# A change to a kernel

A Trainium2 kernel in Tile. Each change is traced through the code before it is run; then its result is given, and at the end why.

## The inputs

From the reference program:

~~~python
D_MODEL = 1024
BATCH = 1
SEQ = 1024
DEPTH = 1
GRID_W = 64
HEAD_DIM = 64
D_MIX = D_MODEL
C_WIDTH = D_MIX // 4
A_WIDTH = ((D_MIX - C_WIDTH) // 2 // HEAD_DIM) * HEAD_DIM
B_WIDTH = D_MIX - C_WIDTH - A_WIDTH
A_HEADS = A_WIDTH // HEAD_DIM
B_HEADS = B_WIDTH // HEAD_DIM
NA_KH = 8
NA_KW = 16
POOL_WINDOWS = (2, 4, 8, 16)
N_POOL_GROUPS = 4
POOL_CH = C_WIDTH // N_POOL_GROUPS
R_W = 32
R_A = 32
R_G = 64
DECAY_SCALE = math.exp(-0.5)
GN_EPS = 64e-5
IN_WIDTH = 3 * A_WIDTH + 3 * B_WIDTH + R_W + R_A + R_G + C_WIDTH
N_GROUPS = 4
EXPERTS_PER_GROUP = 8
N_EXPERTS = N_GROUPS * EXPERTS_PER_GROUP
TOP_K = 2
D_EXPERT = 512
MOE_BLOCK = 128
ALPHA = (2 * DEPTH) ** 0.25
BETA = (8 * DEPTH) ** -0.25
LN_EPS = 1e-5
NEG_INF = -1e30
kernel_name = "hybrid_natten_rwkv7_pool_hmoe_encoder"
~~~

The reference program's inputs, by name, type and shape:

~~~text
x: float32 [1, 1024, 1024]
c: float32 [1, 1024]
w_mod: float32 [1, 1024, 6144]
b_mod: float32 [1, 6144]
w_in: float32 [1, 1024, 2688]
na_rpb: float32 [1, 6, 15, 31]
rw_conv: float32 [1, 3, 1152]
rw_w0: float32 [1, 2, 384]
rw_w_up: float32 [1, 2, 32, 384]
rw_a0: float32 [1, 2, 384]
rw_a_up: float32 [1, 2, 32, 384]
rw_g_up: float32 [1, 64, 384]
rw_k_k: float32 [1, 384]
rw_k_a: float32 [1, 384]
rw_r_k: float32 [1, 6, 64]
rw_gn_gain: float32 [1, 384]
rw_gn_bias: float32 [1, 384]
pool_w: float32 [1, 4, 64, 64]
pool_scale: float32 [1, 256]
w_out: float32 [1, 1024, 1024]
ln1_gain: float32 [1, 1024]
ln1_bias: float32 [1, 1024]
ln2_gain: float32 [1, 1024]
ln2_bias: float32 [1, 1024]
moe_w_group: float32 [1, 1024, 4]
moe_b_group: float32 [1, 4]
moe_w_expert: float32 [1, 1024, 32]
moe_b_expert: float32 [1, 32]
moe_w_gate: float32 [1, 32, 1024, 512]
moe_w_up: float32 [1, 32, 1024, 512]
moe_w_down: float32 [1, 32, 512, 1024]
~~~

## The kernel

This version passes the check below. Parts that the changes do not touch are left out, as marked.

~~~python
import itertools
import math
from contextlib import ExitStack, nullcontext
import numpy as np
import concourse.bass as bass
import concourse.tile as tile
from concourse import mybir
F32 = mybir.dt.float32
F32R = mybir.dt.float32r
I32 = mybir.dt.int32
AF = mybir.ActivationFunctionType
OP = mybir.AluOpType
AX = mybir.AxisListType
PSUM = bass.MemoryType.PSUM
DRAM = bass.MemoryType.DRAM
D = 1024
S = 1024
# ... lines 18 to 24 left out
NB, NPRE, NX, NY, NP = 3, 3, 2, 2, 50
# ... lines 26 to 28 left out
def _consts():
# ... lines 30 to 91 left out
    add("ecol", np.stack([p, 4 * p, np.where(p < NPRE, p, 0), p >= NPRE, p == 0], axis=1))
    add("m3", np.broadcast_to((128 * np.arange(8)[:, None] + np.array([0, 32, 64])).reshape(1, 24), (128, 24)))
    add("before", np.broadcast_to(2 * np.arange(1, 16) + (3 - NPRE), (128, 15)))
# ... lines 95 to 107 left out
class Builder:
# ... lines 109 to 152 left out
    def load_w(self, wp, c0, to=None):
# ... lines 154 to 157 left out
        hi, lo = ((to or wp).tile([128, D], F32, name=n, bufs=3).bitcast(F32R).rearrange("p (k n) -> p k n", k=8)
# ... lines 159 to 180 left out
    def phase1(self):
# ... lines 182 to 185 left out
        self.wd = dt("wd", 2, 3, 128, 2, 1040)
# ... lines 187 to 189 left out
        with ExitStack() as ctx:
# ... lines 191 to 197 left out
            with pool("xs", 2, side="right") as xs:
# ... lines 199 to 209 left out
                for tt in range(8):
                    xt = (xs.tile([128, D], F32, name="xt", bufs=XTB) if tt < XTB else
                          wp.tile([128, D], F32, name=("w_h", "w_l")[tt % 2]))
# ... lines 213 to 343 left out
    def norm_rows(self, pool, src, sums, junk, dst, gain, bias, alone, out_sum):
        nc, n = self.nc, -1.0 / D
# ... lines 346 to 351 left out
        nc.scalar.activation(mv[:, 2:3], mv[:, 1:2], AF.Sqrt, bias=self.eps[:, 0:1], scale=1.0 / D)
# ... lines 353 to 382 left out
    def pool_branch(self, st, ps, g, h):
# ... lines 384 to 388 left out
        W = S + 16
        a = st.tile([128, W], F32, name="pa", bufs=1)
        b = st.tile([128, W], F32, name="pb", bufs=1)
        nc.vector.tensor_add(a[:, 1:W], h[:, 0:W - 1], h[:, 1:W])
        cur, other, lo, hi = a, b, 1, W
# ... lines 394 to 408 left out
        y = st.tile([128, W], F32, name="pa", bufs=1)[:, 0:S]
# ... lines 410 to 451 left out
    def lora(self, ps, lb):
        nc, C = self.nc, self.C
        for d in range(2):
# ... lines 455 to 462 left out
            for ct in range(3):
# ... lines 464 to 479 left out
                nc.sync.dma_start(self.wd[d, ct], wf)
# ... lines 481 to 490 left out
    def natten(self, hp, at, ps):
# ... lines 492 to 494 left out
        for h in range(2):
            src = bass.AP(tensor=self.rpbd.tensor, offset=self.rpbd.offset + (2 * hp + h) * 15 * 8192 + 63,
# ... lines 497 to 568 left out
    def rwkv_prep(self, hp, pp, ps, exact):
# ... lines 570 to 618 left out
        for d in range(2):
            incl = slice(1, 65) if d == 0 else slice(0, 64)
            excl = slice(0, 64) if d == 0 else slice(1, 65)
            for nh in range(2):
                ns = slice(512 * nh, 512 * nh + 512)
                wa = pp.tile([128, 2, 8, 65], F32, name="wa", bufs=2)
                nc.sync.dma_start(wa.rearrange("p a c j -> p a (c j)"), self.wd[d, hp][:, :, 520 * nh:520 * nh + 520])
# ... lines 626 to 684 left out
    def rwkv_solve(self, am, rp, first=False):
# ... lines 686 to 701 left out
        T = rp.tile([128, 32, 32], F32, name="T")
# ... lines 703 to 717 left out
    def rwkv_inverse(self, am, t, rp, tp, ps):
# ... lines 719 to 737 left out
        for g in range(4):
            lo, y1 = self.lo, self.y1
# ... lines 740 to 747 left out
            for h in range(2):
                for b in range(2):
                    nc.scalar.activation(y1[Q(h, b), :, Q(h, 1 - b)], py[Q(h, b), :, 0:32], AF.Copy, scale=-1.0)
            px = ps.tile([128, 4, 64], F32, name="g")
            for j in range(4):
                c = 4 * g + j
                nc.tensor.matmul(px[:, j], y1[:, j], te[:, c:c + 2].rearrange("p c s -> p (c s)"), start=True, stop=True)
# ... lines 755 to 758 left out
    def rwkv_scan(self, hp, am, tt, rp, ps, after, yp=None):
# ... lines 760 to 782 left out
        def direction(d):
            B, K = slice(64 * d, 64 * d + 64), slice(64 - 64 * d, 128 - 64 * d)
            at = lambda step: divmod(step if d == 0 else 15 - step, 4)
            def start(step):
                g, j = at(step)
# ... lines 788 to 790 left out
                for h in range(2):
                    nc.tensor.matmul(p[B, 0, H[h]], am[:, j, h, B], sv[:, j, H[h]], start=h == 0, stop=step == 0,
                                     skip_group_check=True)
                return p
            def output(step, p, S0):
                g, j = at(step)
# ... lines 797 to 814 left out
            for step in range(16):
                g, j = at(step)
                zr, sv, bt = group(d, g)
                if j == (2 if d == 0 else 1) and step < 12:
# ... lines 819 to 825 left out
                if S0 is not None and step < 15:
# ... lines 827 to 837 left out
                last = step, p, S0
                if step == 15:
# ... lines 840 to 842 left out
                pn = start(step + 1)
                yield
                sn = self.sn[d][step % 2]
# ... lines 846 to 852 left out
                yield "step"
            output(*last)
        def run():
# ... lines 856 to 858 left out
            while live:
                ends = 0
                for it in list(live):
# ... lines 862 to 865 left out
                    ends += got == "step"
# ... lines 867 to 904 left out
    def phase3_weights(self, p3, wp, mk):
        nc, I = self.nc, self.I
        self.wo = []
        for k in range(8):
            w = mk.tile([128, D], F32, name=("m_l", "m_h")[k % 2])
            r = 128 * (0, 1, 2, 3, 4, 6, 7, 5)[k]
            nc.sync.dma_start(w, I["w_out"][0, r:r + 128, :])
            self.wo.append(self.split(wp, w, [128, D], f"wo{k}", 1, (nc.gpsimd, nc.vector)[WOE[k]]))
        self.rows = p3.tile([128, 3, D], F32, name="rows")
        nc.sync.dma_start(self.rows[:, 2], self.rows_d[2])
        for i, nm in enumerate(("ln1_gain", "ln1_bias")):
            nc.sync.dma_start(self.rows[:, i], I[nm][0:1, :].to_broadcast([128, D]))
# ... lines 917 to 922 left out
    def phase3(self, p3, wo, mk, ps):
        nc, tc, I, C = self.nc, self.tc, self.I, self.C
        rows = self.rows
        with ExitStack() as ctx:
# ... lines 927 to 935 left out
            row1 = wk.tile([128, D], F32, name="row1", bufs=1)
            g1 = wk.tile([128, D], F32, name="g1", bufs=1)
            def load(tt):
                ts = slice(128 * tt, 128 * tt + 128)
                m = mk.tile([128, 7, 128], F32, name="m", bufs=MB)
                got = nc.sync.dma_start(m, self.mixd[:, :, ts].rearrange("k p t -> p k t")).ins
                t = wk.tile([128, D], F32, name="t", bufs=4)
                nc.sync.dma_start(t, I["x"][0, ts, :])
                if tt == 0:
                    nc.sync.dma_start(g1, self.rows_d[0])
                    nc.sync.dma_start(row1, self.rows_d[1])
                return m, t, got
            loaded = [load(tt) for tt in range(LA)]
            alone = lambda tt: tt >= ALONE
            def project(tt):
                if tt + LA < 8:
                    loaded.append(load(tt + LA))
                m, t, got = loaded[tt]
                mh, ml = (mk.tile([128, D], F32, name=n).bitcast(F32R).rearrange("p (k t) -> p k t", k=8)
# ... lines 955 to 976 left out
            def norms(tt, x1, sm, cum):
                ts = slice(128 * tt, 128 * tt + 128)
                u = wk.tile([128, D], F32, name="u", bufs=3)
# ... lines 980 to 1013 left out
    def route_tile(self, tt, pl, cum, wk, ps):
# ... lines 1015 to 1065 left out
        if cum is not None:
            new = tile(32, "cum")
            V.tensor_add(new, cum, A)
            return new
        return A
    def router(self, tc):
        nc, I = self.nc, self.I
        self.rtc = tc
        with ExitStack() as ctx:
            p = ctx.enter_context(tc.tile_pool(name="rt", bufs=1))
            ps = ctx.enter_context(tc.tile_pool(name="psr", bufs=2, space=PSUM))
            self.expert_load(2, (self.wg[2], self.wu[2], self.wd[2]), range(3))
            self.route(p, ps)
    def route(self, p, ps):
# ... lines 1080 to 1091 left out
        low = p.tile([1, NPRE], I32, name="low")
        for x in range(NPRE):
# ... lines 1094 to 1106 left out
        V.scalar_tensor_tensor(nB, C["kbase"], NPRE - 0.5, nB, op0=OP.is_gt, op1=OP.mult)
# ... lines 1108 to 1110 left out
        V.tensor_scalar(tot[:, 1:2], tot[:, 1:2], float(NPRE - 1), None, op0=OP.add)
# ... lines 1112 to 1116 left out
        V.tensor_scalar(col(5), col(3), 2.0, float(3 - NPRE) + 4096.0, op0=OP.mult, op1=OP.add)
# ... lines 1118 to 1142 left out
        V.tensor_scalar(w[E, 0:15], C["before"][E], col(1), None, op0=OP.is_le)
# ... lines 1144 to 1147 left out
        V.scalar_tensor_tensor(col(2), col(1), float(NPRE), col(2), op0=OP.add, op1=OP.add)
# ... lines 1149 to 1181 left out
        w3, ty, ex = T(24), T(8), T(8)
        V.tensor_scalar(w3[E], C["m3"][E], cnt[E, 32:33], None, op0=OP.is_lt)
        V.tensor_reduce(ty[E], w3[E].rearrange("p (a b) -> p a b", b=3), axis=AX.X, op=OP.add)
        V.tensor_scalar(ex[E], ty[E], 1.0, None, op0=OP.min)
        V.scalar_tensor_tensor(ty[E], ex[E], ec(1), ty[E], op0=OP.mult, op1=OP.add)
# ... lines 1187 to 1195 left out
        V.tensor_tensor(cl[:, 0:NPRE], cl[:, 0:NPRE], low, op=OP.max)
# ... lines 1197 to 1199 left out
        new = p.tile([1, NP], I32, name="new")
        V.tensor_tensor(new[:, 0:NP - NB], ce[:, NB:NP], ce[:, 0:NP - NB], op=OP.not_equal)
        V.tensor_tensor(cl[:, NB:NP], cl[:, NB:NP], new[:, 0:NP - NB], op=OP.mult)
# ... lines 1203 to 1222 left out
    def mixer(self, ctx, tc):
# ... lines 1224 to 1229 left out
        with pool("ps2", space=PSUM) as ps0:
            with ExitStack() as left:
# ... lines 1232 to 1234 left out
                with pool("ri", side="right") as ri, pool("at", side="right") as at:
                    self.lo = ri.tile([128, 4, 128], F32, name="lo")
                    self.y1 = ri.tile([128, 4, 128], F32, name="y1")
                    self.sn = [[rp.tile([128, 128], F32, name=f"sn{d}{i}") for i in range(2)] for d in range(2)]
                    for t in [self.lo, self.y1] + self.sn[0] + self.sn[1]:
# ... lines 1240 to 1262 left out
    def plan(self, am, ri, rp, ps, bank, fill):
# ... lines 1264 to 1277 left out
        for hp in range(3):
            y, scan = then
            for i, _ in enumerate(scan):
                if hp and i == OUT:
                    self.rwkv_out(*old, rp, ps, ri)
# ... lines 1283 to 1298 left out
            if hp < 2:
                old = hp, y
# ... lines 1301 to 1303 left out
    def experts(self):
# ... lines 1305 to 1308 left out
        wg, wu, wd = self.wg, self.wu, self.wd
        idx, code, ident, xg = self.idx, self.code, self.C["ident"], self.xg
        y = sb("m_y", [128, NY, D])
        o = _CONST_COLS["bdones"][0]
        assert _CONST_COLS["iota128"][0] - o >= D + 160
        g2, ls = self.cst[:, o:o + D], self.cst[:, o + D:o + D + 160].rearrange("p (t n) -> p t n", t=8)
# ... lines 1315 to 1318 left out
        of = [w[:, i] for w in (wd[0], wd[1]) for i in range(4)]
# ... lines 1320 to 1324 left out
        junk = wd[2][:, 0]
# ... lines 1326 to 1328 left out
        py = [pt(f"m_py{i}") for i in range(2)]
        sems = {}
        names = ["T0", "T1", "xh", "xl", "hH", "lH", "hD", "lD", "fH", "fD", "hl", "fin", "sil", "h", "ht", "hs", "y0", "y1", "e0", "e1", "late", "g2", "o"]
        names += [f"l{i}" for i in range(8)] + ["x1a", "x1b", "tail_pe", "tail_act", "tail_dve"]
        names += [f"{w}{b}" for w in "GUD" for b in range(NB)]
# ... lines 1334 to 1336 left out
        sem = sems.__getitem__
        W = [I["moe_w_gate"][0], I["moe_w_up"][0], I["moe_w_down"][0]]
# ... lines 1339 to 1354 left out
        def go_on(e, g, new, end, step):
            if g + 1 < SURE:
                step(g + 1)
            elif g + 1 == NP:
                end()
            else:
                with e.If(new == 0):
                    end()
                with e.If(new > 0):
                    step(g + 1)
        def pipeline(e, rows, head, down, turn):
            def step(g, old, c):
                new = size(e, g + 1) if g + 1 < NP else None
                by_size(e, c, lambda t: head(g, t))
                if new is not None:
                    by_size(e, new, lambda t: rows(g + 1, t))
                if g and down:
                    by_size(e, old, lambda t: down(g - 1, t))
                if turn:
                    by_size(e, c, lambda t: turn(g, t))
                go_on(e, g, new, lambda: down and by_size(e, c, lambda t: down(g, t)), lambda k: step(k, c, new))
            c = size(e, 0)
            by_size(e, c, lambda t: rows(0, t))
            step(0, None, c)
        def wait(e, name, v):
            if v > 0:
                e.wait_ge(sem(name), v)
        def part(g, H, k):
            b, r = g % NB, (k if H else 8 + k) % RING
            return (wgu[b][:, :, k] if H else wd[b][:, k].rearrange("p (i n) -> p i n", i=2)), rh[:, r], rl[:, r]
        def free(e, g, H, k, end):
            if H and k >= RING:
                wait(e, "fH", 8 * g + k - RING + 1)
            elif H:
                wait(e, "fH", 8 * g - 1 + min(k, 1))
                if k < 2:
                    wait(e, "fD", 3 * (g - 2) + k + 2)
                else:
                    wait(e, "y1", g - 1)
            elif k == 3:
                wait(e, "fD", 3 * g + 1)
            else:
                wait(e, "fH", 8 * g + 8 if end else 8 * g + 14 + k)
                if end:
                    wait(e, "y1", g)
        def slices(e, g, c, which, end=False):
            if which is None:
                return
            with e.If(c == 3):
                for H, k in which:
                    w, hi, lo = part(g, H, k)
                    n = 8 * g + k + 1 if H else 4 * g + k + 1
                    x = "H" if H else "D"
                    if e is self.act:
                        if k == 0:
                            for y in "GU" if H else "D":
                                e.wait_ge(sem(f"{y}{g % NB}"), 16 * (g // NB + 1))
                        free(e, g, H, k, end)
                        e.copy(hi, w).then_inc(sem("h" + x), 1)
                    else:
                        e.wait_ge(sem("h" + x), n)
                        e.tensor_sub(lo, w, hi.bitcast(F32)).then_inc(sem("l" + x), 1)
        def split_pipeline(e, rows, head, out, turn):
            H = lambda *ks: [(1, k) for k in ks]
            Dn = lambda *ks: [(0, k) for k in ks]
            def step(g, old, c):
                new = size(e, g + 1) if g + 1 < NP else None
                slices(e, g, c, H(3, 4, 5, 6, 7))
                if g:
                    slices(e, g - 1, old, Dn(0, 1, 2))
                by_size(e, c, lambda t: head(g, t))
                if new is not None:
                    by_size(e, new, lambda t: rows(g + 1, t))
                if g:
                    slices(e, g - 1, old, Dn(3))
                if new is not None:
                    slices(e, g + 1, new, H(0, 1))
                if g and out:
                    by_size(e, old, lambda t: out(g - 1, t))
                if new is not None:
                    slices(e, g + 1, new, H(2))
                turn(g, c)
                def end():
                    slices(e, g, c, Dn(0, 1, 2, 3), True)
                    if out:
                        by_size(e, c, lambda t: out(g, t))
                go_on(e, g, new, end, lambda k: step(k, c, new))
            c = size(e, 0)
            by_size(e, c, lambda t: rows(0, t))
            slices(e, 0, c, H(0, 1, 2))
            step(0, None, c)
        tail = self.tail_plan(sem, yall, x1a, of, ls, gain, bias, [(pgu[0], pgu[1]), tuple(pT), tuple(py)], junk)
        with nc.Block() as blk:
            @blk.sync
            def _(e):
                sent = []
                def load(dst, src, name, n, on=None):
                    if len(sent) >= 2:
                        e.wait_ge(*sent[-2])
                    e.dma_start(dst, src, cond=on).then_inc(sem(name), 16)
                    sent.append((sem(name), 16 * n))
                def finish(g):
                    for x in sent[-3:]:
                        e.wait_ge(*x)
                    wait(e, "T1", g + 1)
                    for i, n in enumerate(("ln2_gain", "ln2_bias")):
                        e.dma_start(self.late[:, i], I[n][0:1, :].to_broadcast([128, D])).then_inc(sem("late"), 16)
                    wait(e, "fH", 8 * (g - (g - 2) % NB + 1))
                    for i, w in enumerate((wg[2], wu[2])):
                        e.dma_start(w.rearrange("p (t k) n -> p t (k n)", k=2),
                                    self.x1d[512 * i:512 * i + 512, :].rearrange("(t p) d -> p t d", p=128)
                                    ).then_inc(sem("x1" + "ab"[i]), 16)
                    for k in range(g - NY + 1, g + 1):
                        wait(e, f"sc{k % NY}", 16 * (k // NY + 1))
# ... lines 1469 to 1494 stand in the diff
                e.wait_ge(sem("o"), 128)
            @blk.gpsimd
            def _(e):
                off = lambda a: bass.IndirectOffsetOnAxis(ap=a, axis=0)
                c = []
                def gather(g, c):
                    by_size(e, c, lambda t: e.indirect_dma_start(
                        out=xg[0:t, g % NX], out_offset=None, in_=self.u2d, in_offset=off(idx[0:t, g:g + 1]),
                        bounds_check=S - 1, oob_is_err=False).then_inc(sem(f"xg{g % NX}"), 16))
                def rows_out(g, c):
                    def send(t):
                        e.wait_ge(sem("e0"), g + 1)
                        e.wait_ge(sem("e1"), g + 1)
                        e.indirect_dma_start(
                            out=self.ys_d, out_offset=off(idx[0:t, NP + g:NP + g + 1]), in_=y[0:t, g % NY], in_offset=None,
                            bounds_check=2 * S + NPRE - 1, oob_is_err=False).then_inc(sem(f"sc{g % NY}"), 16)
                    by_size(e, c, send)
                def landed(g):
                    wait(e, f"sc{g % NY}", 16 * (g // NY + 1))
                def refill(g, c):
                    wait(e, "T1", g - NX + 1)
                    gather(g, c)
                def step(g, c):
                    k = g + 1 + NX
                    if k < NP:
                        c = c + [size(e, k)]
                        if_any(e, c[-1], k, lambda: refill(k, c[-1]))
                    rows_out(g, c[0])
                    go_on(e, g, c[1] if g + 1 < NP else None, lambda: [landed(k) for k in range(g - NY + 1, g + 1)],
                          lambda k: step(k, c[1:]))
                for g in range(NX + 1):
                    c.append(size(e, g))
                    refill(g, c[g])
                step(0, c)
            @blk.tensor
            def _(e):
                mm = e.matmul
                def rows(g, t):
                    e.wait_ge(sem(f"xg{g % NX}"), 16 * (g // NX + 1))
                    for hf in range(2):
                        for j in range(4):
                            k = 4 * hf + j
                            i = e.transpose(pT[hf][:, t * j:t * j + t], xg[0:t, g % NX, k:D:8], ident[0:t, 0:t])
                        i.then_inc(sem(f"T{hf}"), 1)
                def parts(b, t):
                    return (((0, wu[b], 0), (64, wg[b], 0)) if t == 64 else
                            ((0, wu[b], 0), (32, wu[b], 256), (64, wg[b], 0), (96, wg[b], 256)))
                def passes(g, H, k, out, hi, lo, first, last, done):
                    _, wh, wl = part(g, H, k)
                    n, x = (8 * g + k + 1, "H") if H else (4 * g + k + 1, "D")
                    e.wait_ge(sem("h" + x), n)
                    for l in (hi, lo):
                        for i in range(2):
                            mm(out[i], l, wh[:, i], start=first and l is hi, stop=False)
                    e.wait_ge(sem("l" + x), n)
                    for i in range(2):
                        done(i, mm(out[i], hi, wl[:, i], start=False, stop=last))
                def head(g, t):
                    b, n = g % NB, g // NB + 1
                    e.wait_ge(sem("xh"), 2 * g + 2)
                    e.wait_ge(sem("xl"), 2 * g + 2)
                    if t == 128:
                        for k in range(8):
                            passes(g, 1, k, pgu, xTr[:, k], xTl[:, k], k == 0, k == 7,
                                   lambda i, m: m.then_inc(sem("fH"), 1) if i else None)
                    else:
                        e.wait_ge(sem(f"G{b}"), 16 * n)
                        e.wait_ge(sem(f"U{b}"), 16 * n)
                        n = 8 * t
                        for k in range(8):
                            for o, w, c in parts(b, t):
                                i = mm(pgu[0][o:o + t, 0:n], xT[:, k, 0:t], w[:, k, c:c + n], start=k == 0, stop=k == 7)
                        i.then_inc(sem("fH"), 8)
                def turn(g, t):
                    e.wait_ge(sem("h"), 2 * g + 2)
                    n, r = (512, 128) if t == 128 else (8 * t, 64)
                    for j in range(n // 128):
                        i = e.transpose(ph[:, r * j:r * j + r], h[0:r, 128 * j:128 * j + 128], ident[0:r, 0:r])
                    i.then_inc(sem("ht"), 1)
                def down(g, t):
                    b = g % NB
                    e.wait_ge(sem("hs"), g + 1)
                    wait(e, "e0", g)
                    wait(e, "e1", g)
# ... lines 1579 to 1588 left out
                    else:
                        e.wait_ge(sem(f"D{b}"), 16 * (g // NB + 1))
                        n = 8 * t
                        for a in range(64 // t):
                            for j in range(n // 128):
                                f = a * n // 128 + j
                                for o in range(0, 128, t):
                                    c = o // t * n
                                    i = mm(py[0][o:o + t, 0:n], hT[:, 64 * j + t * a:64 * j + t * a + t],
                                           wd[b][:, f, c:c + n], start=f == 0, stop=f == 3)
# ... lines 1599 to 1618 left out
            def out(e, g, t, q):
# ... lines 1620 to 1627 left out
                else:
# ... lines 1629 to 1632 left out
                    if q:
                        e.sem_inc(sem("lD"), 4)
                        e.sem_inc(sem("hl"), 1)
                i.then_inc(sem(f"e{q}"), 1)
            @blk.scalar
            def _(e):
                self.act = e
                def head(g, t):
# ... lines 1641 to 1645 left out
                    else:
                        e.activation(sil[0:64, 0:8 * t], pgu[0][64:128, 0:8 * t], AF.Silu).then_inc(sem("sil"), 2)
                        e.sem_inc(sem("hH"), 8)
                def turn(g, t):
# ... lines 1650 to 1652 left out
                    if t != 128:
                        e.sem_inc(sem("hD"), 4)
# ... lines 1655 to 1658 left out
            def _(e):
                def head(g, t):
# ... lines 1661 to 1665 left out
                    else:
# ... lines 1667 to 1669 left out
                        e.sem_inc(sem("lH"), 8)
# ... lines 1671 to 1675 left out
                e.sem_inc(sem("fin"), 1)
                tail(e, "dve")
        ctx.close()
    def tail_plan(self, sem, yall, x1a, of, ls, gain, bias, banks, junk):
# ... lines 1680 to 1684 left out
        dg, eps = self.wd[2][:, 2:4].rearrange("p a (j n) -> p (a j) n", n=128), self.leps
        gates = self.gtw.rearrange("p j t -> p (j t)")
        ident, alpha = self.C["ident"], self.wd[2][:, 1, 0:128]
        hs = [slice(0, 512), slice(512, D)]
# ... lines 1689 to 1710 left out
        def mean(tt):
            op("dve", "mean", tt, [("sum1", tt)], lambda e: e.tensor_scalar(
                col(tt, 12), col(tt, 0), col(tt, 1), -1.0 / D, op0=OP.add, op1=OP.mult))
# ... lines 1714 to 1719 left out
        def deviation(tt):
            op("act", "sq", tt, [("mean", tt)], lambda e: e.activation(junk, of[tt], AF.Square, bias=col(tt, 12),
                                                                      accum_out=col(tt, 13)))
            op("act", "sd", tt, [("sq", tt)], lambda e: e.activation(col(tt, 14), col(tt, 13), AF.Sqrt, bias=eps,
                                                                    scale=1.0 / D))
# ... lines 1725 to 1768 left out
def build(nc, I, out):
    dram = lambda n, shape, dt=F32: nc.dram_tensor(n, shape, dt, kind="Internal").ap()
    b = Builder(nc, I, out)
    b.x1d = dram("x1_s", (S, D))
    b.u2d = dram("u2_s", (S, D))
    b.ys_d = dram("ys_s", (2 * S + NPRE, D))
    b.rows_d = dram("rows_s", (4, 128, D))
# ... lines 1776 to 1786 left out
    with ExitStack() as ctx:
# ... lines 1788 to 1802 left out
        n -= NX * D + 3 * 512
        assert n >= 0
        b.xg = sbr("m_xg", [128, NX, D])
# ... lines 1806 to 1811 left out
        b.wg, b.wu, b.wd = zip(*[b.expert_views(w[:, 0:12288].rearrange("p (i n) -> p i n", i=3)) for w in ws])
# ... lines 1813 to 1820 left out
def kernel(**inputs):
# ... lines 1822 to 1825 left out
    for name in _INS + ["consts"]:
        a = _CONSTS if name == "consts" else np.ascontiguousarray(inputs[name])
        arrays[f"in_{name}_dram"] = a
        I[name] = nc.dram_tensor(f"in_{name}_dram", a.shape, mybir.dt.from_np(a.dtype), kind="ExternalInput").ap()
    out = nc.dram_tensor("out_0_dram", (1, S, D), F32, kind="ExternalOutput").ap()
# ... lines 1831 to 1833 left out
~~~

## The check

Each version is built for the chip and then run in the instruction-level simulator with its race detector on. The run must end, and the outputs must be finite and agree with the reference within bounds. A version can fail by a data race, a semaphore race, a deadlock, NaN or inf, wrong values, a read of memory that it has not written, or a refusal by the build. The simulator fills memory that was never written with NaN and refuses most reads of bytes that still belong to an earlier tile. Tile gives a tile its slot at its first write; tiles of one tag take their slots in the order in which the code first writes them, while other ready work may be reordered; a deadlock over slots is found when the kernel is built.

## Change 1, to the kernel above

~~~diff
--- before.py
+++ after.py
@@ -1469,26 +1469,39 @@
                     for tt in range(8):
                         e.dma_start(yall[tt], self.ys_d[256 * tt:256 * tt + 256, :].rearrange("(t j) n -> t j n", j=2)
                                     ).then_inc(sem(f"l{tt}"), 16)
-                def step(g):
+                def load_down(g, ex):
+                    if g < NPRE:
+                        e.sem_inc(sem(f"D{g}"), 16)
+                    else:
+                        wait(e, "y1", max(g - NB + 1, 0))
+                        load(wd[g % NB], W[2][bass.ds(ex[1], 1)].rearrange("o (j p) n -> p (o j) n", p=128),
+                             f"D{g % NB}", g // NB + 1, ex[0])
+                def step(g, old):
                     b, n = g % NB, g // NB + 1
                     new = size(e, g + 1) if SURE <= g + 1 < NP else None
+                    ex = None
                     if g < NPRE:
-                        for x in "GUD":
+                        for x in "GU":
                             e.sem_inc(sem(f"{x}{b}"), 16)
                     else:
                         on = e.snap(e.value_load(code[0:1, 2 * NP + g:2 * NP + g + 1], min_val=0, max_val=1)) > 0
                         ev = e.snap(e.value_load(code[0:1, NP + g:NP + g + 1], min_val=0, max_val=31))
+                        ex = on, ev
                         gu = lambda w: w[bass.ds(ev, 1)].rearrange("o (p k) n -> p (o k) n", k=8)
                         wait(e, "fH", 8 * max(g - NB + 1, 0))
                         load(wg[b], gu(W[0]), f"G{b}", n, on)
                         load(wu[b], gu(W[1]), f"U{b}", n, on)
-                        wait(e, "y1", max(g - NB + 1, 0))
-                        load(wd[b], W[2][bass.ds(ev, 1)].rearrange("o (j p) n -> p (o j) n", p=128), f"D{b}", n, on)
+                    if g:
+                        load_down(g - 1, old)
                     m = len(sent)
-                    go_on(e, g, new, lambda: finish(g), step)
+                    def end():
+                        load_down(g, ex)
+                        finish(g)
+                        del sent[m:]
+                    go_on(e, g, new, end, lambda k: step(k, ex))
                     del sent[m:]
                 e.dma_start(g2, self.rows_d[3]).then_inc(sem("g2"), 16)
-                step(0)
+                step(0, None)
                 for tt in range(8):
                     e.wait_ge(*tail.at("add", tt))
                     e.dma_start(self.out[0, 128 * tt:128 * tt + 128, :], of[tt]).then_inc(sem("o"), 16)
~~~

### Trace

1. The single hunk changes the sync-queue program in `experts`. It adds `load_down(g, ex)`. The `D{b}` increment, the `y1` wait and the `wd` load leave `step(g)`; they now run for block g-1 after the G and U loads of step g, or for block g inside `end()` before `finish`. `on, ev` travel on as `ex`/`old`. Touched: `wd[0..2]`, semaphores `D0..D2`, `G*`, `U*`, `y1`, `fH`, the list `sent`, and sync registers.

2. Counts of D, with NB = NPRE = 3. Step 0: G0, U0 += 16. Step 1: G1, U1, then `load_down(0)` gives D0 = 16. Step 2: D1 = 16. Step 3: wait `fH` >= 8, load G0, U0 (n = 2), then `load_down(2)` gives D2 = 16. Step 4: `fH` >= 16, G1, U1, then `load_down(3)`: `y1` >= 1, load `wd[0]`, D0 -> 32. For g < 3, `D{g}` equals `D{g % NB}`. Each block gets exactly one D increment, and readers wait `16 * (g // NB + 1)`, which matches n in `load_down`. At g = 49, `go_on` calls `end()`: `load_down(49)` loads `wd[1]` with n = 17, D1 = 272.

3. Is `wd[g % 3]` overwritten while block g-3 is still read? The guard `wait(e, "y1", max(g - NB + 1, 0))` has the same value relative to its block: for block 3, `y1` >= 1, block 0's down pass. Its increment is in lines left out, but `free` uses `y1` >= g-1 and >= g as the count of finished down passes. The wait still stands directly before the load it guards, and the load is only issued later, so this closes.

4. Can the later D(g-1) close a cycle? D(g-1) now sits behind `wait fH >= 8*(g-2)`, meaning heads 0..g-3 done. D2 needs head(0). On the tensor engine, `step(g)` runs head(g), rows(g+1), down(g-1), turn(g), so head(g) needs down(g-2), hence D(g-2). Head(g-3) needs D(g-5), issued two sync steps earlier. On the scalar engine, `Dn(0,1,2)` of block g-1 waits D(g-1) in its step g. The `H` slices for head(g-3) lie in its steps g-4 and g-3, behind waits on D(g-4) at most (k = 0 in step g-3), issued in sync step g-3. No wait looks ahead of the sync order.

5. The other direction: `y1` >= g-3 in sync step g needs down(g-4). That lies in tensor step g-3 and needs D(g-4), G(g-3), U(g-3), all issued by sync step g-3. Scalar step g-3 holds `Dn(3)` of g-4 before `H(0, 1)` of g-2, and G(g-2) is issued in step g-2 anyway. At the end, `load_down(g)` waits `y1` >= g-2, down(g-3), needing D(g-3) and G(g-2), both issued. No deadlock follows.

6. The throttle `e.wait_ge(*sent[-2])`. New order of `sent`: G(3), U(3), G(4), U(4), D(3), G(5), U(5), D(4). G(4) waits G0 >= 32, U(4) waits U0 >= 32, D(3) waits G1 >= 32, G(5) waits U1 >= 32, U(5) waits D0 >= 32, D(4) waits G2 >= 32. Each entry is a DMA already issued, and each value is a full multiple of 16.

7. Can two DMAs be in flight on one semaphore? The Trainium skill, "DMA: Bandwidth & Descriptors", warns that a shared count can then be met early. D(g) and D(g+3) share `D{b}`; U(g+2) waits D(g) in full, long before D(g+3) is issued. For D(2), a `sem_inc` on D2 in step 3 precedes the DMA for D(5) in step 6, and that DMA stands behind `y1` >= 3, so the reader of D2 >= 16 has passed. When `on` is false, the `cond` DMA is used in the same form as before, with the same `on` for the same block.

8. Trace-time state of `sent` across branches. `go_on` traces `end()` under `If(new == 0)` and then `step(g + 1)` under `If(new > 0)`. `load_down(g, ex)` in `end` appends D(g). Left there, U(g+1) would wait on a D(g) not yet issued on that path. `del sent[m:]` inside `end` removes it, with m taken after `load_down(g - 1, old)`. The later branch therefore sees G(g), U(g), D(g-1).

9. `finish` waits `sent[-3:]`. In the end path, `sent` ends G(g), U(g), D(g-1), D(g), so the three are U(g), D(g-1), D(g), and G(g) is dropped. Does the `x1a` DMA into `wg[2]` race with G(g) when g % 3 = 2? D(g-1) was issued behind `sent[-2]` = G(g), provided g-1 >= 3. For g = 5: order G(5), U(5), D(4); D(4) waits G2 >= 32. In addition `wait fH >= 8*(g - (g-2) % 3 + 1)` = 48 requires head(5), which waits G2 and U2. For g = 3, D(2) is a `sem_inc`, so `sent` is G(3), U(3), D(3); all three are waited on.

10. The tail reuses `wd`: `of` in `wd[0]`, `wd[1]`, and `junk`, `dg`, `alpha` in `wd[2]`. D(g) has landed before any DMA of `finish` is issued, and D(g-2) was waited on by U(g). The places of `yall` and `late` are in lines left out. The `yall` loads follow the waits on `sc`, which need every block's output.

11. Values carried across the `If`. `on` and `ev` are `snap` results from step g-1, used in step g after a new pair is loaded. The recursion nests `step(g + 1)` inside `If(new > 0)`, so the definition dominates the use on both branches. `old` and `c` from `size` are carried the same way in `pipeline`. At most two pairs plus `new` are needed at once. For g-1 = 2, `old` is None, and `load_down` takes the `g < NPRE` branch without indexing it. `W[2][bass.ds(ex[1], 1)]` and the rearrange are unchanged in shape. How the builder assigns sequencer registers, the Trainium skill does not say.

12. Reads of `code` are unchanged, and no new memory is named or allocated.

13. Weighing. The D counts match their readers, the wait graph points only backwards in the sync order, and the list is repaired per branch. The riskiest new access is the late write of `wd[g % NB]` in `end()` next to the tail's reuse; the `y1` wait before it and `for x in sent[-3:]` after it close it, while the dropped G(g) is covered by the throttle and the `fH` wait. The residual doubt is the longer life of the snapped registers at build time. The forecast is a pass.

Verdict before the run: it passes the check (chance of passing: 85 in 100).

### Result

The version passed the check. It also gave the right result on a Trainium2 chip.

## Why change 1 passed

A near version deadlocked:

~~~text
DeadlockException: Deadlock detected!
simulate(): machine quiescent with 42 timeline(s) still parked — deadlock:
  core 0 I-11494: parked on SemWait { wait: SyncWait { sync_type: semaphore, id: 142, ant_name: Some("m_D0"), wait_mode: sem_ge_imm, wait_value: Some(96), wait_reg: None }, receive_overhead_ns: 0 }
  core 0 I-15036: parked on SemWait { wait: SyncWait { sync_type: semaphore, id: 118, ant_name: Some("m_e0"), wait_mode: sem_ge_imm, wait_value: Some(15), wait_reg: None }, receive_overhead_ns: 8 }
[cut]
~~~

From that version to this one:

~~~diff
--- before.py
+++ after.py
@@ -1498,4 +1498,5 @@
                         load_down(g, ex)
                         finish(g)
+                        del sent[m:]
                     go_on(e, g, new, end, lambda k: step(k, ex))
                     del sent[m:]
~~~

The weak place is the Python list `sent`, which is state kept while tracing, not while running. `go_on` traces `end()` under `If(new == 0)` and then `step(g + 1)` under `If(new > 0)`. Before the change `end` was only `finish`, which appends nothing. Now `load_down(g, ex)` appends the entry for D(g).

The rule comes from the code: `load` waits on `sent[-2]`, so the list must hold only DMAs issued on the path being traced. `del sent[m:]` inside `end` restores it to G(g), U(g), D(g-1).

In the near version the stale entry stays. G(g+1) waits on D(g-1), which is harmless. U(g+1) then waits on D(g), which this path issues only after U(g+1), so the sync queue waits on itself. The message shows `m_D0` at 96 = 16 × 6, which is `g % NB` = 0 and `g // NB + 1` = 6, so g = 15. I-11494 is likely the throttle before U(16), which fits an unprinted `SURE` of 16. The wait on `m_e0` for 15 is likely `rows_out` of block 14: the vector engine's `out` for block 14 stands behind its `H(0, 1)` of block 16, which needs the scalar engine's `H(0, 1)` of that block, and that waits on U1 when the block takes the `If(c == 3)` branch of `slices`. The near version on a chip: not run.

The trace in hindsight. Step 8 decided it: it named the stale D(g) entry, the wait of U(g+1) on it and the `del` that removes it.

Step 4 has one false statement and one bound that holds but names too late a wait; neither changes its conclusion. "Issued two sync steps earlier": D(g-5) is issued in sync step g-4, four steps before step g. "Behind waits on D(g-4) at most": `H(3, 4, 5, 6, 7)` precedes `Dn(0, 1, 2)` in step g-3, so the latest such wait is on D(g-5).

Steps 3, 5 and 10 rested on left-out lines (the `y1` increment, the places of `yall` and `late`), and step 11 on unknown register assignment. The clean build and run settle these doubts for the tested inputs.

To carry over. When a change makes one branch of a run-time `If` append to a trace-time list that later waits are taken from, check that the list is restored before the sibling branch is traced. Walk the next two loads on that sibling path and confirm that each awaited DMA is issued earlier on it.
